# A change to a kernel

A Trainium2 kernel in Tile. Each change is traced through the code before it is run; then its result is given, and at the end why.

## The inputs

From the reference program:

~~~python
D_MODEL = 2048
BATCH = 1
SEQ = 256
DEPTH = 1
PLE_DIM = 256
D_FF = 5632
DIFF_HEADS = 8
DIFF_HEAD_DIM = 64
DIFF_V_DIM = 2 * DIFF_HEAD_DIM
DIFF_WIDTH = DIFF_HEADS * 2 * DIFF_HEAD_DIM
HGRN_HEADS = 8
HGRN_K = 128
HGRN_V = 128
HGRN_WIDTH = HGRN_HEADS * HGRN_K
HGRN_CHUNK = 64
Q_BLOCK = 128
REL_BUCKETS = 32
REL_MAX_DIST = 128
N_IN = 3 * DIFF_WIDTH + 4 * HGRN_WIDTH + 2 * D_MODEL
EPS = 1e-6
kernel_name = "hybrid_diffattn_hgrn2_macaron_block"
_drawn_inputs = setup_inputs
def setup_inputs(seed: int = 0) -> dict:
    key = jax.random.key(seed)
    ks = jax.random.split(key, 32)
    def nrm(k, shape, scale):
        return jax.random.normal(k, shape, jnp.float32) * scale
    def gain(k, shape):
        return 1.0 + 0.1 * jax.random.normal(k, shape, jnp.float32)
    L = DEPTH
    return {
        'x': nrm(ks[0], (BATCH, SEQ, D_MODEL), 1.0),
        'p': nrm(ks[1], (L, BATCH, SEQ, PLE_DIM), 1.0),
        'ffn1_norm': gain(ks[2], (L, D_MODEL)),
        'ffn1_w_gate': nrm(ks[3], (L, D_MODEL, D_FF), D_MODEL ** -0.5),
        'ffn1_w_up': nrm(ks[4], (L, D_MODEL, D_FF), D_MODEL ** -0.5),
        'ffn1_w_down': nrm(ks[5], (L, D_FF, D_MODEL), D_FF ** -0.5),
        'mix_norm': gain(ks[6], (L, D_MODEL)),
        'w_in': nrm(ks[7], (L, D_MODEL, N_IN), D_MODEL ** -0.5),
        'q_norm': gain(ks[8], (L, DIFF_HEAD_DIM)),
        'k_norm': gain(ks[9], (L, DIFF_HEAD_DIM)),
        'lambda_q1': nrm(ks[10], (L, DIFF_HEAD_DIM), 0.1),
        'lambda_k1': nrm(ks[11], (L, DIFF_HEAD_DIM), 0.1),
        'lambda_q2': nrm(ks[12], (L, DIFF_HEAD_DIM), 0.1),
        'lambda_k2': nrm(ks[13], (L, DIFF_HEAD_DIM), 0.1),
        'diff_subln': gain(ks[14], (L, DIFF_V_DIM)),
        'rel_bias': nrm(ks[15], (REL_BUCKETS, DIFF_HEADS), 0.5),
        'hgrn_lb_logits': nrm(ks[16], (L + 1, HGRN_WIDTH), 0.5),
        'hgrn_norm': gain(ks[17], (L, HGRN_V)),
        'w_branch_a': nrm(ks[18], (L, DIFF_WIDTH, D_MODEL), DIFF_WIDTH ** -0.5),
        'w_branch_b': nrm(ks[19], (L, HGRN_WIDTH, D_MODEL), HGRN_WIDTH ** -0.5),
        'w_out': nrm(ks[20], (L, D_MODEL, D_MODEL), D_MODEL ** -0.5),
        'ffn2_norm': gain(ks[21], (L, D_MODEL)),
        'ffn2_w_gate': nrm(ks[22], (L, D_MODEL, D_FF), D_MODEL ** -0.5),
        'ffn2_w_up': nrm(ks[23], (L, D_MODEL, D_FF), D_MODEL ** -0.5),
        'ffn2_w_down': nrm(ks[24], (L, D_FF, D_MODEL), D_FF ** -0.5),
        'ple_gate_norm': gain(ks[25], (L, D_MODEL)),
        'w_ple_gate': nrm(ks[26], (L, D_MODEL, D_MODEL), D_MODEL ** -0.5),
        'w_ple_proj': nrm(ks[27], (L, PLE_DIM, D_MODEL), PLE_DIM ** -0.5),
        'ple_post_norm': gain(ks[28], (L, D_MODEL)),
    }
def setup_inputs(seed=0):
    import zlib
    import numpy as np
    out = dict(_drawn_inputs(seed))
    spreads = {}
    factors = {'lambda_q1': 200.0,
     'hgrn_lb_logits': 3.654,
     'ple_gate_norm': 3.434,
     'lambda_q2': 60.696,
     'lambda_k2': 26.336}
    for name, (base, spread) in spreads.items():
        noise = np.random.default_rng([zlib.crc32(name.encode()), seed]).standard_normal(out[name].shape)
        drawn = base * np.exp(spread * noise) if base else spread * noise
        out[name] = __import__('jax').numpy.asarray(drawn.astype(out[name].dtype))
    for name, factor in factors.items():
        out[name] = (out[name] * factor).astype(out[name].dtype)
    return out
~~~

## The kernel

This version passes the check below.

~~~python
import math
from contextlib import ExitStack
import numpy as np
import concourse.bass as bass
import concourse.tile as tile
from concourse import mybir
from concourse._compat import with_exitstack
F32 = mybir.dt.float32
F32R = mybir.dt.float32r
BF16 = mybir.dt.bfloat16
I32 = mybir.dt.int32
AF = mybir.ActivationFunctionType
ALU = mybir.AluOpType
AX = mybir.AxisListType
PSUM = bass.MemoryType.PSUM
DRAM = bass.MemoryType.DRAM
P = 128
SEQ = 256
NT = SEQ // P
D = 2048
KD = D // P
DFF = 5632
NH = 8
HD = 64
VD = 128
PLE = 256
NB = 512
HALF = NB // 2
EPS = 1e-6
BUCKETS = 32
MAX_DIST = 128
NEG = -1e30
LAMBDA_INIT = 0.8 - 0.6 * math.exp(-0.3 * 0)
TOEP = 384
LEVELS = [1, 2, 4, 8, 16, 32, 64]
G_FFN1, G_MIX, G_FFN2, G_PLE = range(4)
S_Q, S_K, S_SUB, S_HG = range(4)
AHEAD = 3
WARM = 12
@with_exitstack
def block_kernel(ctx: ExitStack, tc: tile.TileContext, a: dict, out: bass.AP):
    nc = tc.nc
    ctx.enter_context(tc.manual_schedule())
    base = ctx.enter_context(tc.tile_pool(name="base", bufs=1))
    wp = ctx.enter_context(tc.tile_pool(name="wp", bufs=4))
    psA = ctx.enter_context(tc.tile_pool(name="psA", bufs=4, space=PSUM))
    psT = ctx.enter_context(tc.tile_pool(name="psT", bufs=2, space=PSUM))
    psM = ctx.enter_context(tc.tile_pool(name="psM", bufs=2, space=PSUM))
    dr = ctx.enter_context(tc.tile_pool(name="dr", bufs=1, space=DRAM))
    uid = [0]
    def T(pool, shape, tag, dt=F32, **kw):
        uid[0] += 1
        return pool.tile(shape, dt, tag=tag, name=f"{tag}_{uid[0]}", **kw)
    def tcol(tt):
        return slice(tt * P, (tt + 1) * P)
    def ccol(c):
        return slice(c * NB, (c + 1) * NB)
    plan = []
    def add(w, chunks, groups):
        plan.extend((w, c, g) for c in chunks for g in range(groups))
    KG, FG, HG = KD // 2, DFF // P // 2, NH // 2
    MIX = ["q0", "k0", "v0", "q1", "k1", "v1", "i0", "i1", "a0", "f0", "o0", "f1", "o1", "g0", "g1", "a1", "a2", "a3"]
    FIRST = {"q": 0, "k": 2, "v": 4, "o": 6, "f": 8, "i": 10, "g": 12, "a": 14, "b": 18}
    add("gu1", range(DFF // HALF), KG)
    add("down1", range(D // NB), FG)
    for m in MIX:
        add("w_in", [FIRST[m[0]] + int(m[1])], KG)
    add("w_a", range(4), HG)
    for c in range(4):
        add("w_in", [FIRST["b"] + c], KG)
        add("w_b", [c], HG)
    add("w_out", range(4), KG)
    add("gu2", range(DFF // HALF), KG)
    add("down2", range(D // NB), FG)
    add("w_pg", [0], KG)
    add("w_pp", range(4), 1)
    add("w_pg", range(1, 4), KG)
    at = [0]
    ready = {}
    before_prep = {}
    def prep(n):
        if n >= len(plan):
            return
        if n in before_prep:
            before_prep[n]()
        w, c, g = plan[n]
        raw = T(wp, [P, 2, NB], "raw")
        wh = T(wp, [P, 2, NB], "wh", F32R)
        wl = T(wp, [P, 2, NB], "wl", F32R)
        parts = [slice(0, 1), slice(1, 2)] if n == 0 else [slice(0, 2)]
        for ks in parts:
            nc.sync.dma_start(raw[:, ks, :], a[w][c, g][:, ks, :])
        for ks in parts:
            nc.scalar.copy(wh[:, ks, :], raw[:, ks, :])
            nc.vector.tensor_tensor(wl[:, ks, :], raw[:, ks, :], wh[:, ks, :].bitcast(F32), op=ALU.subtract)
        ready[n] = (wh, wl)
    tasks = []
    owed = [False]
    def spawn(task):
        alive = next(task, "end") != "end"
        if owed[0]:
            advance()
        if alive:
            tasks.append(task)
    def advance():
        owed[0] = False
        for t in list(tasks):
            if next(t, "end") == "end":
                tasks.remove(t)
    def drain():
        while tasks:
            advance()
    def product(w, c, groups, act, tail=False):
        AH, AL = act
        acc = [T(psA, [P, NB], "acc") for _ in range(NT)]
        last = 2 * groups - 1
        def mms(n, tt, g):
            wh, wl = ready[n]
            for k2 in range(2):
                kt = 2 * g + k2
                hi, lo = AH[:, kt, tcol(tt)], AL[:, kt, tcol(tt)]
                nc.tensor.matmul(acc[tt], hi, wh[:, k2, :], start=(kt == 0), stop=False)
                nc.tensor.matmul(acc[tt], hi, wl[:, k2, :], start=False, stop=False)
                nc.tensor.matmul(acc[tt], lo, wh[:, k2, :], start=False, stop=(kt == last))
        held = 3 if tail else 0
        for g in range(groups - held):
            n = at[0]
            assert plan[n] == (w, c, g), (plan[n], w, c, g)
            if owed[0]:
                advance()
            prep(n + AHEAD)
            for tt in range(NT):
                mms(n, tt, g)
            del ready[n]
            at[0] += 1
            owed[0] = True
            if g < groups - 1:
                advance()
        for tt in range(NT if held else 0):
            for i in range(held):
                mms(at[0] + i, tt, groups - held + i)
            if tt == 0:
                yield acc
        at[0] += held
        yield acc
    def run(w, c, groups, act):
        return next(product(w, c, groups, act))
    def split(H, L, src, gain=None):
        if gain is None:
            nc.scalar.copy(H, src)
            nc.vector.tensor_tensor(L, src, H.bitcast(F32), op=ALU.subtract)
        else:
            nc.scalar.activation(H, src, AF.Copy, scale=gain)
            nc.vector.scalar_tensor_tensor(L, src, gain, H.bitcast(F32), op0=ALU.mult, op1=ALU.subtract)
    def inv_rms(ss, n, count, tag):
        m = T(base, [P, n], tag + "m", bufs=2)
        nc.vector.tensor_scalar(m, ss, 1.0 / count, EPS, op0=ALU.mult, op1=ALU.add)
        r = T(base, [P, n], tag + "r", bufs=4)
        nc.gpsimd.tensor_tensor(r, m, neghalf[:, :n], op=ALU.pow)
        return r
    def row_rms(ss4):
        ss = T(base, [P, NT], "ss", bufs=2)
        nc.vector.tensor_reduce(ss, ss4, axis=AX.X, op=ALU.add)
        return inv_rms(ss, NT, D, "row")
    def square_sum(dst, src):
        junk = T(base, [P, NB], "junk", bufs=2)
        nc.scalar.activation(junk, src, AF.Square, accum_out=dst)
    def two_k_tiles(src_of, H, L, kt, gain=None):
        tp = T(psT, [P, 2, SEQ], "tp")
        for i in range(2):
            for tt in range(NT):
                nc.tensor.transpose(tp[:, i, tcol(tt)], src_of(tt, kt + i), ident)
        if gain is None:
            split(H[:, kt : kt + 2, :], L[:, kt : kt + 2, :], tp)
        else:
            for i in range(2):
                split(H[:, kt + i, :], L[:, kt + i, :], tp[:, i, :], gain[:, kt + i : kt + i + 1])
    def four_transposes(src):
        tp = T(psT, [P, 4, P], "tp")
        for i in range(4):
            nc.tensor.transpose(tp[:, i, :], src[:, i * P : (i + 1) * P], ident)
        return tp
    def new_act():
        return T(base, [P, KD, SEQ], "AH", F32R), T(base, [P, KD, SEQ], "AL", F32R)
    def new_ss4():
        return T(base, [P, NT, 4], "ss4", bufs=2)
    def residual(acc, c, scale, ss4, act, gain, done=None):
        for tt in range(NT):
            nc.vector.scalar_tensor_tensor(
                x[:, tt, ccol(c)], acc[tt], scale, x[:, tt, ccol(c)], op0=ALU.mult, op1=ALU.add
            )
            square_sum(ss4[:, tt, c : c + 1], x[:, tt, ccol(c)])
        yield
        for k in (0, 2):
            two_k_tiles(lambda tt, kt: x[:, tt, kt * P : (kt + 1) * P], act[0], act[1], 4 * c + k, gain)
            if k == 0:
                yield
        if done is not None:
            done(row_rms(ss4))
    rs = [None]
    def set_rs(r):
        rs[0] = r
    def ffn(gu, down, act, gain_next):
        with tc.tile_pool(name=gu, bufs=1) as fp:
            hH = T(fp, [P, DFF // P, SEQ], "hH", F32R)
            hL = T(fp, [P, DFF // P, SEQ], "hL", F32R)
            def hidden(acc, c):
                while rs[0] is None:
                    yield
                h = []
                for tt in range(NT):
                    s = T(fp, [P, HALF], "s", bufs=2)
                    nc.scalar.activation(s, acc[tt][:, :HALF], AF.Silu, scale=rs[0][:, tt : tt + 1])
                    h.append(T(fp, [P, HALF], "h", bufs=4))
                    nc.vector.scalar_tensor_tensor(
                        h[tt], acc[tt][:, HALF:], rs[0][:, tt : tt + 1], s, op0=ALU.mult, op1=ALU.mult
                    )
                yield
                two_k_tiles(lambda tt, kt: h[tt][:, (kt - 2 * c) * P : (kt - 2 * c + 1) * P], hH, hL, 2 * c)
            for c in range(DFF // HALF):
                acc = run(gu, c, KG, act)
                spawn(hidden(acc, c))
            nact = new_act()
            ss4 = new_ss4()
            for c in range(D // NB):
                acc = run(down, c, FG, (hH, hL))
                spawn(residual(acc, c, 0.5, ss4, nact, gain_next, set_rs if c == 3 else None))
        return nact
    gains = T(base, [P, 4, KD], "gains")
    nc.scalar.dma_start(gains, a["gains"])
    neghalf = T(base, [P, 16], "neghalf")
    nc.vector.memset(neghalf, -0.5)
    warm = T(base, [P, NB], "warm", BF16)
    nc.vector.memset(warm, 0.0)
    spin = T(psM, [P, NB], "ms")
    for _ in range(WARM):
        nc.tensor.matmul(spin, warm[:, :P], warm, start=True, stop=True)
    nc.scalar.activation(T(base, [P, 1], "one"), neghalf[:, 0:1], AF.Silu)
    small = T(base, [P, 4], "small")
    ident = T(base, [P, P], "ident")
    x = T(base, [P, NT, D], "x")
    act = new_act()
    ss4 = new_ss4()
    def load_xT(g):
        xT = T(base, [P, 2, SEQ], "junk", bufs=2)
        nc.sync.dma_start(xT, a["xT"][:, 2 * g : 2 * g + 2, :])
        for i in range(2):
            kt = 2 * g + i
            split(act[0][:, kt, :], act[1][:, kt, :], xT[:, i, :], gains[:, G_FFN1, kt : kt + 1])
    def load_x(i):
        tt, half = divmod(i, 2)
        cols = slice(half * D // 2, (half + 1) * D // 2)
        nc.sync.dma_start(x[:, tt, cols], a["x"][tcol(tt), cols])
    for g in range(KG):
        before_prep[g] = lambda g=g: load_xT(g)
    for i in range(4):
        before_prep[KG - 1 + i] = lambda i=i, f=before_prep.get(KG - 1 + i): (f and f(), load_x(i))
    for n in range(AHEAD):
        prep(n)
    nc.scalar.dma_start(ident, a["ident"])
    nc.scalar.dma_start(small, a["small"])
    def first_sums():
        for i in range(KG - 2):
            yield
        for tt in range(NT):
            for c in range(4):
                square_sum(ss4[:, tt, c : c + 1], x[:, tt, ccol(c)])
                if c % 2:
                    yield
        set_rs(row_rms(ss4))
    spawn(first_sums())
    act = ffn("gu1", "down1", act, gains[:, G_MIX])
    mid = ctx.enter_context(ExitStack())
    mp = mid.enter_context(tc.tile_pool(name="mid", bufs=1))
    GA = T(mp, [P, NT, D], "GA")
    V = T(mp, [P, NT, NH * VD], "V")
    yaH = T(mp, [P, NH, SEQ], "yaH", F32R)
    yaL = T(mp, [P, NH, SEQ], "yaL", F32R)
    gsub = T(mp, [P, 1], "gsub")
    nc.vector.tensor_scalar(gsub, small[:, S_SUB : S_SUB + 1], 1.0 - LAMBDA_INIT, None, op0=ALU.mult)
    def mix(m):
        return run("w_in", FIRST[m[0]] + int(m[1]), KG, act)
    def rcol(tt):
        return rs[0][:, tt : tt + 1]
    def spread(r, groups, width):
        return r.rearrange("p (g o) -> p g o", o=1).to_broadcast([P, groups, width])
    def copy_scaled(acc, dst, c):
        for tt in range(NT):
            nc.scalar.activation(dst[:, tt, ccol(c)], acc[tt], AF.Copy, scale=rcol(tt))
        yield
    def gate(acc, dst, c):
        for tt in range(NT):
            nc.scalar.activation(dst[:, tt, ccol(c)], acc[tt], AF.Sigmoid, scale=rcol(tt))
        yield
    def branch_input(y, H, L, gain):
        for k in range(0, NH, 2):
            tp = T(psT, [P, 2, SEQ], "tp")
            for i in range(2):
                for tt in range(NT):
                    nc.tensor.transpose(tp[:, i, tcol(tt)], y[:, tt, (k + i) * P : (k + i + 1) * P], ident)
            split(H[:, k : k + 2, :], L[:, k : k + 2, :], tp, gain)
            yield
    with tc.tile_pool(name="att", bufs=1) as ap:
        qT = T(ap, [P, NH, SEQ], "qT")
        kT = T(ap, [P, NH, SEQ], "kT")
        dv = T(ap, [P, NT, NH * VD], "dv")
        bias = T(ap, [P, NH, SEQ], "bias")
        neglam = T(ap, [P, 1], "neglam")
        def make_bias():
            relb = T(ap, [BUCKETS + 1, NH], "relb")
            hot = T(ap, [BUCKETS + 1, TOEP], "hot")
            flip = T(ap, [P, P], "flip")
            nc.gpsimd.dma_start(relb[:BUCKETS, :], a["rel_bias"])
            nc.vector.memset(relb[BUCKETS : BUCKETS + 1, :], 1.0)
            nc.gpsimd.dma_start(hot, a["onehot"])
            nc.gpsimd.dma_start(flip, a["flip"])
            lamt = T(ap, [P, 4, HD], "lamt")
            nc.gpsimd.dma_start(lamt, a["lambdas"].partition_broadcast(P))
            yield
            yield
            pv = T(psM, [P, NB], "ms")
            nc.tensor.matmul(pv[:NH, :TOEP], relb, hot, start=True, stop=True)
            vec = T(ap, [NH, TOEP], "hot")
            nc.scalar.copy(vec, pv[:NH, :TOEP])
            toep = dr.tile([NH, TOEP], F32, tag="toep", name="toep")
            nc.gpsimd.dma_start(toep, vec)
            hankel = T(ap, [P, NH, SEQ], "ya")
            nc.gpsimd.dma_start(hankel, bass.AP(toep.tensor, toep.offset, [[1, P], [TOEP, NH], [1, SEQ]]))
            lprod = T(ap, [P, 2, HD], "lprod")
            nc.vector.tensor_tensor(lprod, lamt[:, 0:2, :], lamt[:, 2:4, :], op=ALU.mult)
            lsum = T(ap, [P, 2], "lsum")
            nc.vector.tensor_reduce(lsum, lprod, axis=AX.X, op=ALU.add)
            lexp = T(ap, [P, 2], "lexp")
            nc.scalar.activation(lexp, lsum, AF.Exp)
            nc.vector.scalar_tensor_tensor(
                neglam, lexp[:, 1:2], -LAMBDA_INIT, lexp[:, 0:1], op0=ALU.add, op1=ALU.subtract
            )
            for _ in range(8):
                yield
            for h in range(0, NH, 2):
                fp = T(psM, [P, 2, SEQ], "ms")
                nc.tensor.matmul(fp, flip, hankel[:, h : h + 2, :], start=True, stop=True)
                nc.scalar.copy(bias[:, h : h + 2, :], fp)
                yield
            have.add("bias")
        have = set()
        def normed(acc, dst, c, gain, key):
            rr = []
            for tt in range(NT):
                sq = T(ap, [P, 8, HD], "sq", bufs=2)
                nc.scalar.activation(sq, acc[tt].rearrange("p (g d) -> p g d", d=HD), AF.Square, scale=rcol(tt))
                ss = T(ap, [P, 8], "qks", bufs=2)
                nc.vector.tensor_reduce(ss, sq, axis=AX.X, op=ALU.add)
                rr.append(inv_rms(ss, 8, HD, "qk"))
            yield
            yield
            t = [T(ap, [P, 8, HD], "tok", bufs=2) for _ in range(NT)]
            for tt in range(NT):
                nc.vector.scalar_tensor_tensor(
                    t[tt], acc[tt].rearrange("p (g d) -> p g d", d=HD), rcol(tt), spread(rr[tt], 8, HD),
                    op0=ALU.mult, op1=ALU.mult,
                )
            yield
            for tt in range(NT):
                tp = four_transposes(t[tt].rearrange("p g d -> p (g d)"))
                nc.scalar.activation(dst[:, 4 * c : 4 * c + 4, tcol(tt)], tp, AF.Copy, scale=gain)
                yield
            have.add(key)
        PARTS = ((0, slice(0, SEQ), slice(0, SEQ)), (1, slice(SEQ, 3 * P), slice(P, SEQ)))
        def head(h, ya):
            nmax = T(ap, [P, 2, 2], "nmax", bufs=2)
            ssum = T(ap, [P, 2, 2], "ssum", bufs=2)
            e = T(ap, [P, 2, 3 * P], "e", bufs=2)
            sps = []
            for j in range(2):
                hs = slice(j * HD, (j + 1) * HD)
                sp = T(psM, [P, NB], "ms")
                nc.tensor.matmul(sp[:, 0:SEQ], qT[hs, h, P:SEQ], kT[hs, h, :], start=True, stop=True)
                nc.tensor.matmul(sp[:, SEQ : SEQ + P], qT[hs, h, 0:P], kT[hs, h, 0:P], start=True, stop=True)
                sps.append(sp)
            yield
            for j in range(2):
                for part, cs, bs in PARTS:
                    nc.vector.scalar_tensor_tensor(
                        e[:, j, cs], sps[j][:, cs], HD ** -0.5, bias[:, h, bs], op0=ALU.mult, op1=ALU.add
                    )
                    nc.vector.tensor_reduce(
                        nmax[:, j, part : part + 1], e[:, j, cs], axis=AX.X, op=ALU.max, negate=True
                    )
                    nc.scalar.activation(
                        e[:, j, cs], e[:, j, cs], AF.Exp,
                        bias=nmax[:, j, part : part + 1], accum_out=ssum[:, j, part : part + 1],
                    )
                yield
            rr = T(ap, [P, 2, 2], "rr", bufs=2)
            nc.vector.reciprocal(rr, ssum)
            rl = T(ap, [P, 2], "rl", bufs=2)
            nc.vector.tensor_scalar(rl, rr[:, 1, :], neglam, None, op0=ALU.mult)
            for part, cs, _ in PARTS:
                nc.vector.tensor_scalar(e[:, 1, cs], e[:, 1, cs], rl[:, part : part + 1], None, op0=ALU.mult)
                nc.vector.scalar_tensor_tensor(
                    e[:, 0, cs], e[:, 0, cs], rr[:, 0, part : part + 1], e[:, 1, cs], op0=ALU.mult, op1=ALU.add
                )
            yield
            tp = T(psT, [P, 4, P], "tp")
            for i in range(3):
                nc.tensor.transpose(tp[:, i, :], e[:, 0, i * P : (i + 1) * P], ident)
            aT = T(ap, [P, 3, P], "aT", bufs=2)
            nc.scalar.copy(aT, tp[:, 0:3, :])
            yield
            while f"v{h // 4}" not in have:
                yield
            op = T(psT, [P, 4, P], "tp")
            vs = slice(h * VD, (h + 1) * VD)
            nc.tensor.matmul(op[:, 0, :], aT[:, 2, :], dv[:, 0, vs], start=True, stop=True)
            nc.tensor.matmul(op[:, 1, :], aT[:, 0, :], dv[:, 0, vs], start=True, stop=False)
            nc.tensor.matmul(op[:, 1, :], aT[:, 1, :], dv[:, 1, vs], start=False, stop=True)
            nc.scalar.copy(ya[:, :, vs], op[:, 0:2, :])
        def attention():
            ya = T(ap, [P, NT, NH * VD], "ya")
            for h in range(NH):
                while not {f"q{h // 4}", f"k{h // 4}", "bias"} <= have:
                    yield
                spawn(head(h, ya))
                for _ in range(4):
                    yield
            for _ in range(3):
                yield
            ss = T(ap, [P, NT, NH], "yas")
            for tt in range(NT):
                for g in range(2):
                    sq = T(ap, [P, 4, VD], "sq", bufs=2)
                    nc.scalar.activation(sq, ya[:, tt, ccol(g)].rearrange("p (h v) -> p h v", v=VD), AF.Square)
                    nc.vector.tensor_reduce(ss[:, tt, 4 * g : 4 * g + 4], sq, axis=AX.X, op=ALU.add)
            r = inv_rms(ss.rearrange("p t h -> p (t h)"), NT * NH, VD, "ya")
            yield
            yield
            for tt in range(NT):
                y3 = ya[:, tt, :].rearrange("p (h v) -> p h v", v=VD)
                nc.vector.tensor_tensor(y3, y3, spread(r[:, tt * NH : (tt + 1) * NH], NH, VD), op=ALU.mult)
            yield
            yield from branch_input(ya, yaH, yaL, gsub)
        spawn(make_bias())
        for m in MIX[:9]:
            acc = mix(m)
            c = int(m[1])
            if m[0] in "qk":
                which = "qk".index(m[0])
                spawn(normed(acc, (qT, kT)[which], c, small[:, S_Q + which : S_Q + which + 1], m))
            elif m[0] == "v":
                spawn(copy_scaled(acc, dv, c))
                have.add(m)
                if c == 0:
                    spawn(attention())
            elif m[0] == "i":
                spawn(copy_scaled(acc, V, c))
            else:
                spawn(gate(acc, GA, c))
        acc_f0 = mix("f0")
        drain()
    sgp = mid.enter_context(tc.tile_pool(name="sgp", bufs=1))
    SG = T(sgp, [P, NT, NH * VD], "SG")
    with tc.tile_pool(name="hg", bufs=1) as hp:
        masks = T(hp, [P, len(LEVELS), 64], "masks", I32)
        nc.gpsimd.dma_start(masks, a["masks"])
        lb2 = T(hp, [P, 2, NH], "lb2")
        nc.gpsimd.dma_start(lb2, a["lb"])
        lmax = T(hp, [P, NH], "lmax")
        lb = T(hp, [P, NH], "lbv")
        omlb = T(hp, [P, NH], "omlb")
        def lower_bound():
            yield
            nc.vector.tensor_tensor(lmax, lb2[:, 0, :], lb2[:, 1, :], op=ALU.max)
            for r in range(2):
                nc.vector.tensor_tensor(lb2[:, r, :], lb2[:, r, :], lmax, op=ALU.subtract)
            nc.scalar.activation(lb2, lb2, AF.Exp)
            nc.vector.tensor_tensor(lmax, lb2[:, 0, :], lb2[:, 1, :], op=ALU.add)
            nc.vector.reciprocal(lmax, lmax)
            nc.vector.tensor_tensor(lb, lb2[:, 0, :], lmax, op=ALU.mult)
            nc.vector.tensor_scalar(omlb, lb, -1.0, 1.0, op0=ALU.mult, op1=ALU.add)
        def silu(acc, tt, dst):
            sg = T(hp, [P, NB], "sg", bufs=2)
            nc.scalar.activation(sg, acc[tt], AF.Sigmoid, scale=rcol(tt))
            nc.vector.scalar_tensor_tensor(dst, acc[tt], rcol(tt), sg, op0=ALU.mult, op1=ALU.mult)
        def forget(acc, g, f, k):
            t = [T(hp, [P, NB], "tok", bufs=2) for _ in range(NT)]
            for tt in range(NT):
                nc.scalar.activation(t[tt], acc[tt], AF.Copy, scale=rcol(tt))
            yield
            for tt in range(NT):
                nc.scalar.activation(f[:, :, tt, :], four_transposes(t[tt]), AF.Sigmoid)
                yield
            for i in range(4):
                h = 4 * g + i
                nc.vector.tensor_scalar(
                    f[:, i], f[:, i], omlb[:, h : h + 1], lb[:, h : h + 1], op0=ALU.mult, op1=ALU.add
                )
            nc.vector.tensor_scalar(k, f, -1.0, 1.0, op0=ALU.mult, op1=ALU.add)
        def query(acc, g, q, then):
            t = [T(hp, [P, NB], "tok", bufs=2) for _ in range(NT)]
            for tt in range(NT):
                silu(acc, tt, t[tt])
            yield
            for tt in range(NT):
                nc.scalar.copy(q[:, :, tt, :], four_transposes(t[tt]))
                yield
            yield from then
        def silu_og(acc, c):
            for tt in range(NT):
                silu(acc, tt, SG[:, tt, ccol(c)])
            yield
        def halves(t, m):
            return t.rearrange("p h t (b u m) -> p (h t b) u m", u=2, m=m)
        def scores(f, k, q, A, off):
            for tt in range(NT):
                dp = T(psM, [P, 4, P], "ms")
                for i in range(4):
                    nc.tensor.matmul(dp[:, i, :], k[:, i, tt, :], q[:, i, tt, :], start=True, stop=True)
                nc.vector.tensor_tensor(
                    A[:, :, tt, :], dp, ident.rearrange("p (o n) -> p o n", o=1).to_broadcast([P, 4, P]), op=ALU.mult
                )
                yield
            S = T(hp, [P, 4, NT, P], "S")
            nc.vector.memset(S, 1.0)
            for li, m in enumerate(LEVELS):
                nb = 4 * NT * P // (2 * m)
                fv, Sv, qv = halves(f, m), halves(S, m), halves(q, m)
                qm = T(hp, [P, nb, m], "qm")
                nc.vector.tensor_tensor(qm, qv[:, :, 1, :], fv[:, :, 1, :], op=ALU.mult)
                if m == 1:
                    km = k
                else:
                    km = T(hp, [P, 4, NT, P], "km")
                    nc.vector.tensor_tensor(km, k, S, op=ALU.mult)
                yield
                up_end = fv[:, :, 1, m - 1 : m]
                lo_end = fv[:, :, 0, m - 1 : m]
                nc.vector.tensor_tensor(Sv[:, :, 0, :], Sv[:, :, 0, :], up_end.to_broadcast([P, nb, m]), op=ALU.mult)
                nc.vector.tensor_tensor(fv[:, :, 1, :], fv[:, :, 1, :], lo_end.to_broadcast([P, nb, m]), op=ALU.mult)
                yield
                lp = T(psM, [P, 4, NT, 64], "ms")
                q4 = qm.rearrange("p b m -> p (b m)").rearrange("p (h t n) -> p h t n", t=NT, n=64)
                for i in range(4):
                    for tt in range(NT):
                        nc.tensor.matmul(lp[:, i, tt, :], km[:, i, tt, :], q4[:, i, tt, :], start=True, stop=True)
                Av = A.rearrange("p h t (b u m) -> p (h t) b u m", u=2, m=m)[:, :, :, 1, :]
                lv = lp.rearrange("p h t (b m) -> p (h t) b m", m=m)
                mv = masks[:, li : li + 1, :].to_broadcast([P, 4 * NT, 64]).rearrange("p h (b m) -> p h b m", m=m)
                nc.vector.copy_predicated(Av, mv, lv)
                yield
            qm = T(hp, [P, 4, P], "qm")
            nc.vector.tensor_tensor(qm, q[:, :, 1, :], f[:, :, 1, :], op=ALU.mult)
            km = T(hp, [P, 4, P], "km")
            nc.vector.tensor_tensor(km, k[:, :, 0, :], S[:, :, 0, :], op=ALU.mult)
            yield
            lp = T(psM, [P, 4, P], "ms")
            for i in range(4):
                nc.tensor.matmul(lp[:, i, :], km[:, i, :], qm[:, i, :], start=True, stop=True)
            nc.scalar.copy(off, lp)
        def outputs(A, off, g):
            for tt in range(NT):
                op = T(psM, [P, 4, VD], "ms")
                for i in range(4):
                    vs = slice((4 * g + i) * VD, (4 * g + i + 1) * VD)
                    if tt == 0:
                        nc.tensor.matmul(op[:, i, :], A[:, i, 0, :], V[:, 0, vs], start=True, stop=True)
                    else:
                        nc.tensor.matmul(op[:, i, :], off[:, i, :], V[:, 0, vs], start=True, stop=False)
                        nc.tensor.matmul(op[:, i, :], A[:, i, 1, :], V[:, 1, vs], start=False, stop=True)
                sq = T(hp, [P, 4, VD], "sg", bufs=2)
                nc.scalar.activation(sq, op, AF.Square)
                ss = T(hp, [P, 4], "ybs", bufs=2)
                nc.vector.tensor_reduce(ss, sq, axis=AX.X, op=ALU.add)
                r = inv_rms(ss, 4, VD, "yb")
                yield
                for i in range(4):
                    vs = slice((4 * g + i) * VD, (4 * g + i + 1) * VD)
                    nc.vector.scalar_tensor_tensor(
                        SG[:, tt, vs], op[:, i, :], r[:, i : i + 1], SG[:, tt, vs], op0=ALU.mult, op1=ALU.mult
                    )
                yield
        def recurrence(g, f, k, q):
            A = T(hp, [P, 4, NT, P], "A", bufs=2)
            off = T(hp, [P, 4, P], "off", bufs=2)
            yield from scores(f, k, q, A, off)
            scored[g] = (A, off)
            busy[0] = False
        scored = {}
        busy = [False]
        def start_recurrence(g, f, k, q):
            while busy[0]:
                yield
            busy[0] = True
            yield from recurrence(g, f, k, q)
        spawn(lower_bound())
        fkq = {}
        for g in range(2):
            fkq[g] = tuple(T(hp, [P, 4, NT, P], n, bufs=2) for n in "fkq")
        spawn(forget(acc_f0, 0, fkq[0][0], fkq[0][1]))
        for m in MIX[10:]:
            acc = mix(m)
            c = int(m[1])
            if m[0] == "f":
                spawn(forget(acc, c, fkq[c][0], fkq[c][1]))
            elif m[0] == "o":
                spawn(query(acc, c, fkq[c][2], start_recurrence(c, *fkq[c])))
            elif m[0] == "g":
                spawn(silu_og(acc, c))
            else:
                spawn(gate(acc, GA, c))
        def finish():
            for g in range(2):
                while g not in scored:
                    yield
                yield from outputs(*scored[g], g)
        spawn(finish())
        def branch_a(acc, c):
            for tt in range(NT):
                nc.vector.tensor_tensor(GA[:, tt, ccol(c)], GA[:, tt, ccol(c)], acc[tt], op=ALU.mult)
            yield
        for c in range(4):
            acc = run("w_a", c, HG, (yaH, yaL))
            spawn(branch_a(acc, c))
        acc_b0 = mix("b0")
        drain()
    with tc.tile_pool(name="mrg", bufs=1) as gp:
        ybH = T(gp, [P, NH, SEQ], "ybH", F32R)
        ybL = T(gp, [P, NH, SEQ], "ybL", F32R)
        mH = T(gp, [P, KD, SEQ], "mH", F32R)
        mL = T(gp, [P, KD, SEQ], "mL", F32R)
        gb = [T(gp, [P, NB], f"gb{tt}") for tt in range(NT)]
        def gate_b(acc):
            for tt in range(NT):
                nc.scalar.activation(gb[tt], acc[tt], AF.Sigmoid, scale=rcol(tt))
            yield
        def branch_b(acc, c):
            for tt in range(NT):
                nc.vector.tensor_tensor(gb[tt], gb[tt], acc[tt], op=ALU.mult)
                nc.vector.tensor_tensor(GA[:, tt, ccol(c)], GA[:, tt, ccol(c)], gb[tt], op=ALU.add)
            yield
            for k in (0, 2):
                two_k_tiles(lambda tt, kt: GA[:, tt, kt * P : (kt + 1) * P], mH, mL, 4 * c + k)
                if k == 0:
                    yield
        for _ in branch_input(SG, ybH, ybL, small[:, S_HG : S_HG + 1]):
            pass
        for c in range(4):
            acc = acc_b0 if c == 0 else mix(f"b{c}")
            spawn(gate_b(acc))
            acc = run("w_b", c, HG, (ybH, ybL))
            spawn(branch_b(acc, c))
        act = new_act()
        ss4 = new_ss4()
        for c in range(4):
            acc = run("w_out", c, KG, (mH, mL))
            spawn(residual(acc, c, 1.0, ss4, act, gains[:, G_FFN2], set_rs if c == 3 else None))
    mid.close()
    act = ffn("gu2", "down2", act, gains[:, G_PLE])
    with tc.tile_pool(name="ple", bufs=1) as pp:
        pT = T(pp, [P, 2, SEQ], "pT")
        nc.gpsimd.dma_start(pT, a["pT"])
        gpost = T(pp, [P, D], "gpost")
        nc.gpsimd.dma_start(gpost, a["ple_post"].partition_broadcast(P))
        pact = (T(pp, [P, 2, SEQ], "pH", F32R), T(pp, [P, 2, SEQ], "pL", F32R))
        pg = T(pp, [P, NT, D], "pg")
        pss = new_ss4()
        pr = [None]
        def split_p():
            yield
            split(*pact, pT)
        def embed(acc, c):
            for tt in range(NT):
                square_sum(pss[:, tt, c : c + 1], acc[tt])
                nc.vector.tensor_tensor(pg[:, tt, ccol(c)], acc[tt], gpost[:, ccol(c)], op=ALU.mult)
            if c == 3:
                pr[0] = row_rms(pss)
                yield
                yield
                for tt in range(NT):
                    nc.vector.tensor_scalar(pg[:, tt, :], pg[:, tt, :], pr[0][:, tt : tt + 1], None, op0=ALU.mult)
            yield
        def finish_chunk(acc, c, tts=range(NT), width=NB):
            o = {}
            for tt in tts:
                o[tt] = T(pp, [P, NB], "o", bufs=4)
                for w0 in range(0, NB, width):
                    ws = slice(w0, w0 + width)
                    nc.scalar.activation(o[tt][:, ws], acc[tt][:, ws], AF.Sigmoid, scale=rcol(tt))
            if c == 0:
                for _ in range(8):
                    yield
            for tt in tts:
                for w0 in range(0, NB, width):
                    ws = slice(w0, w0 + width)
                    xs = slice(c * NB + w0, c * NB + w0 + width)
                    nc.vector.tensor_tensor(o[tt][:, ws], o[tt][:, ws], pg[:, tt, xs], op=ALU.mult)
                    nc.vector.tensor_tensor(o[tt][:, ws], o[tt][:, ws], x[:, tt, xs], op=ALU.add)
                    nc.sync.dma_start(out[tcol(tt), xs], o[tt][:, ws])
        spawn(split_p())
        spawn(finish_chunk(run("w_pg", 0, KG, act), 0))
        for c in range(4):
            spawn(embed(run("w_pp", c, 1, pact), c))
        for c in (1, 2):
            spawn(finish_chunk(run("w_pg", c, KG, act), c))
        for tt, acc in enumerate(product("w_pg", 3, KG, act, tail=True)):
            spawn(finish_chunk(acc, 3, [tt], HALF))
        drain()
def _blocks(w):
    k, n = w.shape
    return np.ascontiguousarray(w.reshape(k // (2 * P), 2, P, n // NB, NB).transpose(3, 0, 2, 1, 4))
def _gate_up(gate, up):
    k, n = gate.shape
    both = np.stack([gate.reshape(k, n // HALF, HALF), up.reshape(k, n // HALF, HALF)], axis=2)
    return _blocks(both.reshape(k, 2 * n))
def _feature_major(w):
    n, m = w.shape
    return np.ascontiguousarray(w.reshape(n // P, P, m).transpose(1, 0, 2))
def _buckets(dist):
    n = np.maximum(dist, 0)
    exact = BUCKETS // 2
    nf = np.maximum(n, 1).astype(np.float32)
    large = exact + (
        np.log(nf / np.float32(exact)) / np.float32(math.log(MAX_DIST / exact)) * np.float32(BUCKETS - exact)
    ).astype(np.int32)
    return np.where(n < exact, n, np.minimum(large, BUCKETS - 1))
def _constants():
    j = np.arange(TOEP)
    dist = SEQ - 1 - j
    hot = np.zeros((BUCKETS + 1, TOEP), np.float32)
    ok = dist >= 0
    hot[_buckets(dist)[ok], j[ok]] = 1.0
    hot[BUCKETS, ~ok] = NEG
    s = np.arange(P)[:, None]
    t = np.arange(64)[None, :]
    masks = np.stack([(s // (2 * m) == t // m) & (s % (2 * m) < m) for m in LEVELS], axis=1).astype(np.int32)
    return hot, masks
def _layout(v):
    v = {k: np.asarray(w) for k, w in v.items()}
    hot, masks = _constants()
    f = lambda w: np.ascontiguousarray(w)
    x = v["x"][0]
    gains = np.stack([v[n][0].reshape(KD, P).T for n in ("ffn1_norm", "mix_norm", "ffn2_norm", "ple_gate_norm")], axis=1)
    small = np.stack(
        [np.tile(v["q_norm"][0], 2), np.tile(v["k_norm"][0], 2), v["diff_subln"][0], v["hgrn_norm"][0]], axis=1
    )
    return {
        "xT": _feature_major(f(x.T)),
        "x": f(x),
        "pT": _feature_major(f(v["p"][0, 0].T)),
        "gains": f(gains),
        "small": f(small),
        "ident": np.eye(P, dtype=np.float32),
        "flip": f(np.eye(P, dtype=np.float32)[::-1]),
        "rel_bias": f(v["rel_bias"]),
        "onehot": hot,
        "masks": masks,
        "lambdas": f(np.stack([v[n][0] for n in ("lambda_q1", "lambda_q2", "lambda_k1", "lambda_k2")])),
        "lb": f(v["hgrn_lb_logits"].reshape(2, NH, P).transpose(2, 0, 1)),
        "ple_post": f(v["ple_post_norm"][0]),
        "gu1": _gate_up(v["ffn1_w_gate"][0], v["ffn1_w_up"][0]),
        "down1": _blocks(v["ffn1_w_down"][0]),
        "w_in": _blocks(v["w_in"][0]),
        "w_a": _blocks(v["w_branch_a"][0]),
        "w_b": _blocks(v["w_branch_b"][0]),
        "w_out": _blocks(v["w_out"][0]),
        "gu2": _gate_up(v["ffn2_w_gate"][0], v["ffn2_w_up"][0]),
        "down2": _blocks(v["ffn2_w_down"][0]),
        "w_pg": _blocks(v["w_ple_gate"][0]),
        "w_pp": _blocks(v["w_ple_proj"][0]),
    }
def build(arrays):
    import concourse.bacc as bacc
    nc = bacc.Bacc("TRN2", target_bir_lowering=False, num_devices=1)
    aps = {
        n: nc.dram_tensor(f"in_{n}", w.shape, mybir.dt.from_np(w.dtype), kind="ExternalInput").ap()
        for n, w in arrays.items()
    }
    out = nc.dram_tensor("out_y", (SEQ, D), F32, kind="ExternalOutput").ap()
    with tile.TileContext(nc) as tc:
        block_kernel(tc, aps, out)
    return nc
def kernel(**inputs):
    from concourse.bass_utils import run_bass_kernel_spmd
    arrays = _layout(inputs)
    nc = build(arrays)
    r = run_bass_kernel_spmd(nc, [{f"in_{n}": w for n, w in arrays.items()}], core_ids=[0])
    return r.results[0]["out_y"].reshape(1, SEQ, D)
~~~

## The check

Each version is built for the chip and then run in the instruction-level simulator with its race detector on. The run must end, and the outputs must be finite and agree with the reference within bounds. A version can fail by a data race, a semaphore race, a deadlock, NaN or inf, wrong values, a read of memory that it has not written, or a refusal by the build. The simulator fills memory that was never written with NaN and refuses most reads of bytes that still belong to an earlier tile. Tile gives a tile its slot at its first write; tiles of one tag take their slots in the order in which the code first writes them, while other ready work may be reordered; a deadlock over slots is found when the kernel is built.

## Change 1, to the kernel above

~~~diff
--- before.py
+++ after.py
@@ -72,9 +72,10 @@
     add("w_out", range(4), KG)
     add("gu2", range(DFF // HALF), KG)
     add("down2", range(D // NB), FG)
-    add("w_pg", [0], KG)
-    add("w_pp", range(4), 1)
-    add("w_pg", range(1, 4), KG)
+    for c in (0, 1):
+        add("w_pg", [c], KG)
+        add("w_pp", [2 * c, 2 * c + 1], 1)
+    add("w_pg", [2, 3], KG)
     at = [0]
     ready = {}
     before_prep = {}
@@ -205,6 +206,11 @@
             hH = T(fp, [P, DFF // P, SEQ], "hH", F32R)
             hL = T(fp, [P, DFF // P, SEQ], "hL", F32R)
             def hidden(acc, c):
+                if c == 0 and rs[0] is None:
+                    early = T(fp, [P, NT, NB], "early")
+                    for tt in range(NT):
+                        nc.scalar.copy(early[:, tt, :], acc[tt])
+                    acc = [early[:, tt, :] for tt in range(NT)]
                 while rs[0] is None:
                     yield
                 h = []
@@ -247,26 +253,22 @@
         for i in range(2):
             kt = 2 * g + i
             split(act[0][:, kt, :], act[1][:, kt, :], xT[:, i, :], gains[:, G_FFN1, kt : kt + 1])
-    def load_x(i):
-        tt, half = divmod(i, 2)
-        cols = slice(half * D // 2, (half + 1) * D // 2)
-        nc.sync.dma_start(x[:, tt, cols], a["x"][tcol(tt), cols])
+    def load_x(tt, c):
+        nc.sync.dma_start(x[:, tt, ccol(c)], a["x"][tcol(tt), ccol(c)])
     for g in range(KG):
         before_prep[g] = lambda g=g: load_xT(g)
-    for i in range(4):
-        before_prep[KG - 1 + i] = lambda i=i, f=before_prep.get(KG - 1 + i): (f and f(), load_x(i))
+        before_prep[KG + g] = lambda g=g: load_x(*divmod(g, 4))
     for n in range(AHEAD):
         prep(n)
     nc.scalar.dma_start(ident, a["ident"])
     nc.scalar.dma_start(small, a["small"])
     def first_sums():
-        for i in range(KG - 2):
+        for _ in range(KG):
             yield
         for tt in range(NT):
             for c in range(4):
                 square_sum(ss4[:, tt, c : c + 1], x[:, tt, ccol(c)])
-                if c % 2:
-                    yield
+                yield
         set_rs(row_rms(ss4))
     spawn(first_sums())
     act = ffn("gu1", "down1", act, gains[:, G_MIX])
@@ -361,6 +363,7 @@
                     op0=ALU.mult, op1=ALU.mult,
                 )
             yield
+            yield
             for tt in range(NT):
                 tp = four_transposes(t[tt].rearrange("p g d -> p (g d)"))
                 nc.scalar.activation(dst[:, 4 * c : 4 * c + 4, tcol(tt)], tp, AF.Copy, scale=gain)
@@ -401,6 +404,7 @@
                 nc.vector.scalar_tensor_tensor(
                     e[:, 0, cs], e[:, 0, cs], rr[:, 0, part : part + 1], e[:, 1, cs], op0=ALU.mult, op1=ALU.add
                 )
+            yield
             yield
             tp = T(psT, [P, 4, P], "tp")
             for i in range(3):
@@ -424,7 +428,7 @@
                 spawn(head(h, ya))
                 for _ in range(4):
                     yield
-            for _ in range(3):
+            for _ in range(4):
                 yield
             ss = T(ap, [P, NT, NH], "yas")
             for tt in range(NT):
@@ -438,6 +442,7 @@
             for tt in range(NT):
                 y3 = ya[:, tt, :].rearrange("p (h v) -> p h v", v=VD)
                 nc.vector.tensor_tensor(y3, y3, spread(r[:, tt * NH : (tt + 1) * NH], NH, VD), op=ALU.mult)
+            yield
             yield
             yield from branch_input(ya, yaH, yaL, gsub)
         spawn(make_bias())
@@ -673,11 +678,12 @@
                 square_sum(pss[:, tt, c : c + 1], acc[tt])
                 nc.vector.tensor_tensor(pg[:, tt, ccol(c)], acc[tt], gpost[:, ccol(c)], op=ALU.mult)
             if c == 3:
-                pr[0] = row_rms(pss)
+                r = row_rms(pss)
                 yield
                 yield
                 for tt in range(NT):
-                    nc.vector.tensor_scalar(pg[:, tt, :], pg[:, tt, :], pr[0][:, tt : tt + 1], None, op0=ALU.mult)
+                    nc.vector.tensor_scalar(pg[:, tt, :], pg[:, tt, :], r[:, tt : tt + 1], None, op0=ALU.mult)
+                pr[0] = r
             yield
         def finish_chunk(acc, c, tts=range(NT), width=NB):
             o = {}
@@ -686,9 +692,8 @@
                 for w0 in range(0, NB, width):
                     ws = slice(w0, w0 + width)
                     nc.scalar.activation(o[tt][:, ws], acc[tt][:, ws], AF.Sigmoid, scale=rcol(tt))
-            if c == 0:
-                for _ in range(8):
-                    yield
+            while pr[0] is None:
+                yield
             for tt in tts:
                 for w0 in range(0, NB, width):
                     ws = slice(w0, w0 + width)
@@ -697,11 +702,11 @@
                     nc.vector.tensor_tensor(o[tt][:, ws], o[tt][:, ws], x[:, tt, xs], op=ALU.add)
                     nc.sync.dma_start(out[tcol(tt), xs], o[tt][:, ws])
         spawn(split_p())
-        spawn(finish_chunk(run("w_pg", 0, KG, act), 0))
-        for c in range(4):
-            spawn(embed(run("w_pp", c, 1, pact), c))
-        for c in (1, 2):
+        for c in (0, 1):
             spawn(finish_chunk(run("w_pg", c, KG, act), c))
+            for c2 in (2 * c, 2 * c + 1):
+                spawn(embed(run("w_pp", c2, 1, pact), c2))
+        spawn(finish_chunk(run("w_pg", 2, KG, act), 2))
         for tt, acc in enumerate(product("w_pg", 3, KG, act, tail=True)):
             spawn(finish_chunk(acc, 3, [tt], HALF))
         drain()
~~~

### Trace

1. The hunks in order.
 - Plan tail: reorders `w_pg` and `w_pp` entries; touches `plan`, hence `raw`/`wh`/`wl` contents per index.
 - `hidden`: new tile `early` [P, 2, 512] F32 (4096 B per partition, one slot), ScalarE copies from the two `acc` banks, `acc` rebound.
 - `load_x`: eight [128, 512] loads at prep 8..15 instead of four at 7..10.
 - `first_sums`: eight initial yields, one yield per square sum.
 - `normed`: one extra yield before the transposes (`tok`, `tp`).
 - `head`: one extra yield before its transposes (`e`, `tp`, `aT`).
 - `attention`: four yields instead of three before `ss`, one extra before `branch_input`.
 - `embed`/`finish_chunk`: `pr[0]` set after scaling `pg`; the chunk polls it while holding `o` (4 slots).
 - PLE loop: `w_pg 0`, `w_pp 0,1`, `w_pg 1`, `w_pp 2,3`, `w_pg 2`, `w_pg 3`.

2. Plan. The adds give w_pg0, w_pp0, w_pp1, w_pg1, w_pp2, w_pp3, w_pg2, w_pg3. The calls run `run("w_pg", c...)`, then c2 in (2c, 2c+1), then w_pg 2 and `product("w_pg", 3, ...)`. The `assert plan[n] == (w, c, g)` holds. The tail product uses `held = 3`: its loop ends at g=4, with `prep(n + AHEAD)` having reached g=7. The three held entries are ready.

3. `load_x`. Index 8+g loads `divmod(g, 4)`, so (0,0)..(0,3),(1,0)..(1,3), all eight pieces of `x`. `prep(n + AHEAD)` issues piece g at product step 5+g, i.e. steps 5..12. `load_xT` stays on 0..7, and no key is overwritten. Both lambdas bind `g=g`.

4. Is a square sum ever written before its load? `spawn(first_sums())` is call 1. Product 0 advances after g=0..6: calls 2..8. Call 8 reaches the eighth initial yield. `spawn(hidden(acc, 0))` advances: call 9, the sum of (0,0), loaded at step 5. Product 1 (steps 8..14) gives calls 10..16: sum k comes after step 7+k, its load at 5+k. The last is k=7, sum after step 14, load at step 12. Every read has its DMA written earlier, and Tile adds the wait. Call 17 runs `set_rs(row_rms(ss4))`, in the advance of spawn(hidden 1).

5. Accumulators. `psA` has 4 slots, two per product. Can product 3 need the banks of product 1 before they are read? `hidden(acc, 0)` at spawn finds `rs[0] is None` and copies both banks to `early`, so product 2 takes those banks after copies already written. Hidden 1 yields at its first call (c is 1). Call 17 sets `rs`; tasks are [first_sums, hidden0], so in that same advance hidden0 continues and does Silu from `early`. Hidden 1 is appended and runs at the advance after g=0 of product 2, reading product 1's banks. Product 3's matmuls come a whole product later. No slot cycle: the releasing reads are all written before the reusing writes.

6. Operands of `early`. `nc.scalar.copy(early[:, tt, :], acc[tt])` is a ScalarE PSUM read and SBUF write of F32. The Silu then reads SBUF, and `scalar_tensor_tensor` takes `early` and `s`, both SBUF starting at partition 0, so the differing-quadrant hazard for VectorE does not arise. `acc[tt][:, :HALF]` and `[:, HALF:]` slice [P, 512] correctly. fp32 copying is exact. In the second `ffn`, `rs[0]` is already a tile, so no `early` exists; `set_rs` from w_out chunk 3 happens at the second advance of gu2 product 0, before that hidden is spawned.

7. Space in gu1. `base`: AH, AL, x 49152; junk 4096; warm 1024; ident 512; gains 256; about 1,200 in small tags. `wp`: 4·3·4096 = 49152. `gu1`: 90112 + s 2048 + h 4096 + early 4096 = 100352. The sum is near 205,800 of about 208 KiB usable (224 − 16 KiB, as the Trainium skill's SBUF page gives). More than 5 KiB remains, and the unchanged `hg` phase sums higher, near 211,900.

8. `junk`, 2 slots. The last `xT` is written at prep 7 (step 4) and read by `split` in that call. Square sums first take the tag after step 7. Each slot's reader is already written.

9. `normed`. With products of 8 advances: call 1 squares, call 3 writes `tok`, calls 5 and 6 transpose, call 7 adds the key. The next task to use `tok` writes it at its own call 3, at least 8 advances later. `acc` is still read at call 3. Does a later `have` stall something? k0 is spawned at advance 16, call 7 at advance 22, before `spawn(attention())` after 24. `make_bias` ends at call 15, long before. So head 0 starts at once.

10. Heads. Spawned at advances 24, 28, 32, 36; head 4 waits for k1 (call 7 at 46, seen by the earlier-listed attention at 47), so 47, 51, 55, 59. Head calls: 1 scores, 2 and 3 read `sps`, 4 combines, 5 idle, 6 transposes `e`, 7 writes `ya`. `psM` has 2 slots: both `sps` are read two advances after the spawn, and the next head writes at four. `e` has 2 slots: head h is read at s+5, head h+2 writes at s+9. `aT` likewise. `v1` is added at 48, head 4 needs it at 53.

11. Is `ya` complete before its sums? Head 7's call 7 is at 59+6 = 65. Attention yields 4+4 times after spawning at 59, so `ss` is at 67. All `ya` columns are written first. Scaling at 69, `branch_input` from 71, finished by 75. The f0 product covers 73..79 and `drain()` closes the rest before the pool closes and before w_a reads `yaH`.

12. `tp` (psT, 2 slots): every use writes the bank and its reader inside one step, `head` included, so longer yields cannot leave a bank held.

13. PLE. Does any chunk wait on `pr` past the `o` slots? Chunks 0 and 1 occupy all 4 slots. Embed 3: call 1 `row_rms` at spawn, call 2 after g=0 of w_pg 2, call 3 after g=1 scales `pg` and sets `pr[0] = r`. Chunks 0 and 1, earlier in the list, see it after g=2 and write their DMAs. Chunk 2's Sigmoid comes after g=7. Its slots' last readers are already in the code.

14. `pg` columns: embeds 0..2 write at their spawn, embed 3 at call 1, all before the scaling. Unscaled `pg` cannot be read by a chunk, since `pr` is set after the `tensor_scalar` lines. Chunk 2 and 3 find `pr` set and finish on the first call.

15. PSUM in PLE: w_pp1 reuses w_pg0's banks, read by the Sigmoid at spawn; w_pg1 reuses w_pp0's, read by embed 0 at spawn. `split_p` emits its split in the first advance of w_pg 0, before w_pp 0. `rcol` uses the tile set at g=1 of w_pg 0.

16. Weighing: no fault was found. The riskiest new access is the holding of `o` and of product 1's banks on a polled flag; `pr[0] = r` after g=1 of w_pg 2 and call 17's `set_rs` before product 2 close them. The forecast is that the version passes.

Verdict before the run: it passes the check (chance of passing: 93 in 100).

### Result

The version passed the check.

## Why change 1 passed

A near version deadlocked:

~~~text
DeadlockException: Deadlock detected!
Tile early_92_496 (needed by I-497, InstTensorCopy from kernel.py::212) is waiting for a slot of tag 'early' of pool 'gu1' (bufs=1); all of that tag's slots are held by early_57_326.
Tile raw_120_609 (needed by I-612, InstDMACopy from kernel.py::93) is waiting for a slot of tag 'raw' of pool 'wp' (bufs=4); all of that tag's slots are held by raw_102_515, raw_110_548, raw_114_573, raw_117_591.
If the tiles on a line above must be live at the same time, raise bufs= for their tag or give some of them another tag.
  line 790, in kernel: nc = build(arrays)
  line 784, in build: with tile.TileContext(nc) as tc:
~~~

From that version to this one:

~~~diff
--- before.py
+++ after.py
@@ -207,5 +207,5 @@
             hL = T(fp, [P, DFF // P, SEQ], "hL", F32R)
             def hidden(acc, c):
-                if rs[0] is None:
+                if c == 0 and rs[0] is None:
                     early = T(fp, [P, NT, NB], "early")
                     for tt in range(NT):
~~~

The easiest place to break is the one slot of `early`. `spawn` runs `next(task, "end")` before its own `advance()`. When hidden 1 is spawned, `first_sums` has had 16 calls, and `set_rs(row_rms(ss4))` comes only in call 17, in the advance that follows. So `rs[0]` is still `None` at hidden 1's first call.

In this version `if c == 0 and rs[0] is None:` lets only hidden 0 allocate `early`. Hidden 1 yields and keeps its two PSUM banks. Call 17 sets `rs`, hidden 0 emits its reads of `early` in that same advance, and hidden 1 reads its banks after g=0 of product 2. Product 2 needs only product 0's banks, which the copies already freed.

The near version tests only `rs[0] is None`. Hidden 1 then first writes `early_92_496` in I-497 while `early_57_326` holds the only slot. The reads that free that slot are written later: the Silu on ScalarE, and a `scalar_tensor_tensor` on VectorE that also needs the Silu's `s`. Likely I-497 stands ahead of the Silu on ScalarE, and ahead of the `nc.scalar.copy(wh...)` reads without which `raw` is not freed, hence the second message line.

The rule, from the message and the slot rule of the check: a tile's first write needs a free slot of its tag, so the holder's last readers must be able to run before it.

The trace in hindsight. The forecast was right. Steps 4 and 5 decided it: calls 9 to 16 hold the eight sums, call 17 sets `rs`, and "Hidden 1 yields at its first call (c is 1)" is exactly the guarded line. Step 5 tested the PSUM banks but never asked what a second `early` tile would do, so the slot risk was closed only by implication. The result settles the open space estimate of step 7 and the slot orders of steps 10 and 13 for the build and the simulator; the chip is not run.

To carry over. Under `tc.manual_schedule()`, when a generator task saves data in a tile with one slot until a polled flag is set, and the same engine writes and later reads that tile, count how many tasks make their first call before the flag, including that `spawn` calls `next` before `advance`; only as many may allocate as there are slots.
